# Decoder layer with paged attention, convolution, state-space branch and gated feed-forward

A Trainium2 kernel in Tile, and a series of changes to it. Each change is traced through the code, then its result is given.

The kernel runs one layer over 64 sample tokens and 256 prompt tokens, held with channels on partitions in `x0`. Each weight granule is loaded into `raw` and split into `hi` and `lo`, and `part` adds three matmuls per chunk into a PSUM tile: `hi` by `xh`, `hi` by `xl`, and `lo` by `xh`. The first four column blocks, the queries, accumulate into `kps[0]` to `kps[3]` chunk group by chunk group from regrouped granules kept in `first`. Side work such as `g_sqmm` and `g_dtmm` is written as generators, and `tick`, called inside `part`, advances each by one step. The framework orders instructions by the reads and writes of tiles in code order, and a tag's `bufs` limits how many of its tiles hold slots at once.

## The inputs

The reference program's inputs, by name, type and shape:

~~~text
x_prompt: float32 [1, 256, 2048]
x_sample: float32 [8, 8, 2048]
cache_k: float32 [1, 80, 128, 8, 64]
cache_v: float32 [1, 80, 128, 8, 64]
state_ssm: float32 [1, 8, 16, 64, 128]
state_ssd_conv: float32 [1, 8, 3, 1536]
state_conf_conv: float32 [1, 8, 30, 512]
state_ffn_conv: float32 [1, 8, 2, 5504]
page_table: int32 [8, 8]
norm_mix_g: float32 [1, 2048]
w_in: float32 [1, 2048, 5136]
att_logit_bias: float32 [1, 8]
att_norm_g: float32 [1, 512]
ssd_conv_w: float32 [1, 4, 1536]
ssd_conv_b: float32 [1, 1536]
ssd_dt_bias: float32 [1, 16]
ssd_a_log: float32 [1, 16]
ssd_d: float32 [1, 16]
ssd_norm_g: float32 [1, 1024]
conf_conv_w: float32 [1, 31, 512]
conf_conv_b: float32 [1, 512]
conf_ln_g: float32 [1, 512]
conf_ln_b: float32 [1, 512]
w_out: float32 [1, 2048, 2048]
norm_ffn_g: float32 [1, 2048]
w_up: float32 [1, 2048, 11008]
ffn_conv_w: float32 [1, 3, 5504]
ffn_conv_b: float32 [1, 5504]
w_down: float32 [1, 5504, 2048]
norm_final_g: float32 [2048]
~~~

## The kernel

This version passes the check below. Parts that the changes do not touch are left out, as marked.

~~~python
from contextlib import ExitStack
import numpy as np
import concourse.bass as bass
import concourse.bacc as bacc
import concourse.tile as tile
from concourse import mybir
from concourse.bass_utils import run_bass_kernel_spmd
F32 = mybir.dt.float32
F32R = mybir.dt.float32r
I32 = mybir.dt.int32
U32 = mybir.dt.uint32
AF = mybir.ActivationFunctionType
ALU = mybir.AluOpType
PSUM = bass.MemoryType.PSUM
P = 128
NT = 320
NS = 64
DM = 2048
KC = 16
FC = 43
EPS = 1e-6
NEG = -32768.0
RSQ0 = float(0x5F3759DF)
PAGES = 8
POOL = 80
RAWB, HIB, KVB = 4, 3, 2
GRP = [3, 8, 8, 8, 8, 8]
TT = [(0, 64), (64, 128), (192, 128)]
COLS = [("gffn", 16), ("gfin", 16), ("gatt", 4), ("sw", 48), ("sb", 12), ("sd", 8),
        ("gssd", 8), ("cw", 124), ("cb", 4), ("clg", 4), ("clb", 4), ("fw", 129), ("fb", 43),
        ("abias", 8), ("arow", 1), ("dtb", 16), ("alog", 16)]
COFF = {}
_o = 0
# ... lines 34 to 36 left out
NCOL = _o
def body(ctx, tc, a):
    nc = tc.nc
    V, S, T, G, D = nc.vector, nc.scalar, nc.tensor, nc.gpsimd, nc.sync
    def pool(name, bufs=1, space=None):
        if space is None:
            return ctx.enter_context(tc.tile_pool(name=name, bufs=bufs))
        return ctx.enter_context(tc.tile_pool(name=name, bufs=bufs, space=space))
    cp = pool("cp")
    wp = pool("wp")
    big = pool("big")
    rot = pool("rot")
    psm = pool("psm", 2, PSUM)
    psx = pool("psx", 4, PSUM)
    ones = cp.tile([P, P], F32, name="ones")
    nc.vector.memset(ones, 1.0)
    uid = [0]
    def nm(s):
        uid[0] += 1
        return f"{s}{uid[0]}"
    def mm(out, lhsT, rhs, start=False, stop=False):
        T.matmul(out, lhsT, rhs, start=start, stop=stop, skip_group_check=True)
    def tt(e, out, x, y, op):
        e.tensor_tensor(out=out, in0=x, in1=y, op=op)
    def stt(e, out, x, s, y, op0, op1):
        if e is G:
            assert op0 == ALU.mult and s == 1.0
            return tt(e, out, x, y, op1)
        e.scalar_tensor_tensor(out=out, in0=x, scalar=s, in1=y, op0=op0, op1=op1)
    def ts(e, out, x, s1, op0, s2=None, op1=None):
        if op1 is None:
            e.tensor_scalar(out, x, s1, None, op0=op0)
        else:
            e.tensor_scalar(out, x, s1, s2, op0=op0, op1=op1)
    def act(out, x, f, bias=0.0, scale=1.0):
        S.activation(out, x, f, bias=bias, scale=scale)
    def f32(x):
        return x.bitcast(F32)
    with tc.high_priority():
        warm = psx.tile([P, 512], F32, tag="mx", name="warm")
        for i in range(9):
            mm(warm[:, 0:P], ones, ones, start=True, stop=True)
    def t10(name, dt=F32):
        return big.tile([P, 8, NT], dt, tag="T10", name=name, bufs=8)
    x0 = [t10("x0a"), t10("x0b")]
    gm = cp.tile([P, KC], F32, name="gm")
    with tc.high_priority():
        D.dma_start(out=gm, in_=a["gm"])
    def xload(c, n):
        with tc.high_priority():
            D.dma_start(out=x0[c // 8][:, c % 8:c % 8 + n, :], in_=a["x"][:, c:c + n, :])
    with tc.high_priority():
        act(cp.tile([P, 1], F32, name="t0"), ones[:, 0:1], AF.Copy)
        raw0, lo0, hi0 = (wp.tile([P, 1024], F32 if n == "raw" else F32R, tag=n, name=nm(n), bufs=RAWB if n == "raw" else HIB)
                          for n in ("raw", "lo", "hi"))
        cut0 = [slice(0, 256), slice(256, 1024)]
        D.dma_start(out=raw0[:, cut0[0]], in_=a["w_in"][0, 0][:, cut0[0]])
        tc.keep_in_program_order(D.dma_start(out=x0[0][:, 0:1, :], in_=a["x"][:, 0:1, :]))
        tc.keep_in_program_order(D.dma_start(out=raw0[:, cut0[1]], in_=a["w_in"][0, 0][:, cut0[1]]))
        tc.keep_in_program_order(D.dma_start(out=x0[0][:, 1:2, :], in_=a["x"][:, 1:2, :]))
    cols = cp.tile([P, NCOL], F32, name="cols")
    def col(n, i=0, w=1):
        o = COFF[n][0]
        return cols[:, o + i:o + i + w]
    def wgran(src, nk, e=V):
        with tc.high_priority():
            raw = wp.tile([P, 1024], F32, tag="raw", name=nm("raw"), bufs=RAWB)
            lo = wp.tile([P, 1024], F32R, tag="lo", name=nm("lo"), bufs=HIB)
            hi = wp.tile([P, 1024], F32R, tag="hi", name=nm("hi"), bufs=HIB)
            n = nk * P
            D.dma_start(out=raw[:, :n], in_=src)
            act(hi[:, :n], raw[:, :n], AF.Copy)
            tt(e, lo[:, :n], raw[:, :n], f32(hi[:, :n]), ALU.subtract)
        return hi, lo, nk
    gens, done = [], []
    def spawn(g):
        gens.append(g)
        return g
    now = [0]
    def tick():
        now[0] += 1
        for g in list(gens):
            try:
                next(g)
            except StopIteration:
                gens.remove(g)
    def drain(*gs):
        while any(g in gens for g in gs):
            tick()
    def part(ps, gran, xh, xl, first, last):
        hi, lo, nk = gran
        for k in range(nk):
            h = hi[:, k * P:(k + 1) * P]
            l = lo[:, k * P:(k + 1) * P]
            mm(ps, h, xh[:, k, :], start=(first and k == 0))
            mm(ps, h, xl[:, k, :])
            mm(ps, l, xh[:, k, :], stop=(last and k == nk - 1))
            if k in (3, 7):
                tick()
    def mains(ps, parts):
        for i, (g, xh, xl) in enumerate(parts):
            part(ps, g, xh, xl, i == 0, i == len(parts) - 1)
    def pmain():
        return psm.tile([P, NT], F32, tag="mm", name=nm("mm"))
    def pmix(n=512):
        return psx.tile([P, n], F32, tag="mx", name=nm("mx"))
    def pav():
        return psx.tile([P, 512], F32, tag="av", name=nm("av"), bufs=2)
    def t320(n="t"):
        return rot.tile([P, NT], F32, tag="t320", name=nm(n), bufs=4)
    def rsq(ps, n, d, tag, wide=None):
# ... lines 148 to 150 left out
        else:
            v = rot.tile([P, n], F32, tag="rs_v" + tag, name=nm("v"))
            ri = rot.tile([P, n], I32, tag="rs_r" + tag, name=nm("r"))
            q = rot.tile([P, n], F32, tag="rs_q" + tag, name=nm("q"))
            r = ri.bitcast(F32)
        ts(V, v, ps, 1.0 / d, ALU.mult, EPS, ALU.add)
        V.tensor_scalar(ri, v.bitcast(I32), 1, None, op0=ALU.arith_shift_right)
        ts(V, ri, ri, -1.0, ALU.mult, RSQ0, ALU.add)
        for _ in range(3):
            tt(V, q, r, r, ALU.mult)
            stt(V, q, q, -0.5, v, ALU.mult, ALU.mult)
            stt(V, r, q, 1.5, r, ALU.add, ALU.mult)
        return r
    TS3 = [0, 64, 192]
    def tok_sum(ps, sq, start, stop):
        for i, t0 in enumerate(TS3):
            mm(ps[:, i:i + 1], sq[:, t0:t0 + P], one1, start=(start and i == 0), stop=stop)
    def tok_bcast(ps, r):
        for i, (t0, n) in enumerate(TT):
            mm(ps[:, t0:t0 + n], r[:, i:i + 1].to_broadcast([P, P]), ident[:, :n], start=(i == 0), stop=(i == 2))
    def c2(t, c):
        return t[c // 8][:, c % 8]
    def rms_sum(acc, n=1):
        ps = pmix()
        tok_sum(ps, acc, True, True)
        return rsq(ps[:, 0:3], 3, DM * n, "1")
    def rms_rows(r):
        pb = pmix()
        tok_bcast(pb, r)
        rb = rot.tile([P, NT], F32, tag="rb1", name=nm("rb"))
        V.tensor_copy(rb, pb[:, :NT])
        return rb
    xh = [t10("xha", F32R), t10("xhb", F32R)]
    xl = [t10("xla", F32R), t10("xlb", F32R)]
    def xsplit(c, n):
        with tc.high_priority():
            for c in range(c, c + n):
                act(c2(xh, c), c2(x0, c), AF.Copy, scale=gm[:, c:c + 1])
                stt(V, c2(xl, c), c2(x0, c), gm[:, c:c + 1], f32(c2(xh, c)), ALU.mult, ALU.subtract)
    first = []
    with tc.high_priority():
        act(hi0[:, cut0[0]], raw0[:, cut0[0]], AF.Copy)
        act(c2(xh, 0), c2(x0, 0), AF.Copy, scale=gm[:, 0:1])
        tt(V, lo0[:, cut0[0]], raw0[:, cut0[0]], f32(hi0[:, cut0[0]]), ALU.subtract)
        stt(V, c2(xl, 0), c2(x0, 0), gm[:, 0:1], f32(c2(xh, 0)), ALU.mult, ALU.subtract)
        act(c2(xh, 1), c2(x0, 1), AF.Copy, scale=gm[:, 1:2])
        act(hi0[:, cut0[1]], raw0[:, cut0[1]], AF.Copy)
        stt(V, c2(xl, 1), c2(x0, 1), gm[:, 1:2], f32(c2(xh, 1)), ALU.mult, ALU.subtract)
        tt(V, lo0[:, cut0[1]], raw0[:, cut0[1]], f32(hi0[:, cut0[1]]), ALU.subtract)
    first.append((hi0, lo0, 8))
    def wfirst(g):
        first.append(wgran(a["w_in"][g // 2, g % 2], 8))
    xload(2, 2)
    wfirst(1)
    xsplit(2, 2)
    wfirst(2)
    xload(4, 2)
    xsplit(4, 2)
    xload(6, 2)
    xsplit(6, 2)
    wfirst(3)
    xload(8, 4)
    xload(12, 4)
    sqt = [t10("sqa"), t10("sqb")]
    for c in range(8):
        act(c2(sqt, c), c2(x0, c), AF.Square)
    it_i = cp.tile([P, P], I32, tag="scr", name="it_i", bufs=1)
    G.iota(it_i, [[1, P]], base=0, channel_multiplier=0)
    itf = cp.tile([P, P], F32, name="itf")
    G.tensor_copy(itf, it_i)
    ip_i = cp.tile([P, 1], I32, name="ip_i")
    G.iota(ip_i, [[0, 1]], base=0, channel_multiplier=1)
    ipf = cp.tile([P, 1], F32, name="ipf")
    G.tensor_copy(ipf, ip_i)
    ident = cp.tile([P, P], F32, name="ident")
    ts(G, ident, itf, ipf, ALU.is_equal)
    identr = cp.tile([P, P], F32R, name="identr")
    ts(G, identr, itf, ipf, ALU.is_equal)
    triU = cp.tile([P, P], F32, name="triU")
    ts(G, triU, itf, ipf, ALU.is_ge)
    triS = cp.tile([P, P], F32, name="triS")
    ts(G, triS, itf, ipf, ALU.is_lt)
    mkP = cp.tile([P, P], F32R, name="mkP")
    ts(G, mkP, itf, ipf, ALU.is_ge, NEG, ALU.mult)
    mkD = cp.tile([P, P], F32R, name="mkD")
    ts(G, mkD, itf, ipf, ALU.is_lt, NEG, ALU.mult)
    one1 = ones[:, 0:1]
    zero1 = cp.tile([P, 1], F32, name="zero1")
    V.memset(zero1, 0.0)
    blk2 = cp.tile([P, 32], F32, name="blk2")
# ... lines 241 to 243 left out
    seqi = cp.tile([P, 1], I32, name="seqi")
    V.tensor_scalar(seqi, ip_i, 63, 3, op0=ALU.bitwise_and, op1=ALU.arith_shift_right)
    seqf = cp.tile([P, 1], F32, name="seqf")
    G.tensor_copy(seqf, seqi)
    smask2 = cp.tile([P, 8], F32, name="smask2")
    ts(G, smask2, itf[:, :8], seqf, ALU.is_equal)
    smask = smask2[:NS]
    same = cp.tile([NS, 8, 8], F32, name="same")
    G.tensor_copy(same, smask.unsqueeze(2).to_broadcast([NS, 8, 8]))
    samef = same.rearrange("p a b -> p (a b)")
    triU8 = cp.tile([NS, NS], F32, name="triU8")
    tt(G, triU8, triU[:NS, :NS], samef, ALU.mult)
    triS8 = cp.tile([NS, NS], F32, name="triS8")
    tt(G, triS8, triS[:NS, :NS], samef, ALU.mult)
    mk8 = cp.tile([P, NS], F32R, name="mk8")
    ts(G, mk8, itf[:, :NS], 0.0, ALU.mult)
    ts(G, mk8[:NS], triU8, 1.0, ALU.subtract, -NEG, ALU.mult)
    qi = cp.tile([P, 1], I32, name="qi")
    V.tensor_scalar(qi, ip_i, 7, None, op0=ALU.bitwise_and)
    qf = cp.tile([P, 1], F32, name="qf")
    G.tensor_copy(qf, qi)
    mkS = cp.tile([P, 8], F32, name="mkS")
    ts(G, mkS, itf[:, 0:8], qf, ALU.is_ge, NEG, ALU.mult)
    mod32 = cp.tile([P, 1], I32, name="mod32")
    V.tensor_scalar(mod32, ip_i, 31, None, op0=ALU.bitwise_and)
    modf = cp.tile([P, 1], F32, name="modf")
    G.tensor_copy(modf, mod32)
    sel16 = cp.tile([P, 16], F32, name="sel16")
    ts(G, sel16, itf[:, 0:16], modf, ALU.is_equal)
    onesr = cp.tile([P, P], F32R, name="onesr")
    half = cp.tile([P, P], F32R, name="half")
    hm2 = cp.tile([P, 8], F32, name="hm2")
    par_i = cp.tile([P, 2], I32, name="par_i")
    parf = cp.tile([P, 2], F32, name="parf")
    def g_ssdconst():
        ts(G, onesr, itf, 0.0, ALU.mult, 1.0, ALU.add)
        V.tensor_scalar(par_i[:, 0:1], ip_i, 1, None, op0=ALU.bitwise_and)
        V.tensor_scalar(par_i[:, 1:2], ip_i, 31, 1, op0=ALU.bitwise_and, op1=ALU.arith_shift_right)
        G.tensor_copy(parf, par_i)
        yield
        ts(G, half, itf, 64.0, ALU.is_ge, parf[:, 0:1], ALU.is_equal)
        ts(G, hm2, itf[:, :8], parf[:, 1:2], ALU.is_equal)
    blkT = cp.tile([P, 512], F32, name="blkT")
    def g_blkT():
        hd_i = blkT.bitcast(I32)
        G.iota(hd_i.rearrange("p (a b d) -> p a b d", a=4, b=2), [[32, 4], [1, 2], [0, 64]], base=0, channel_multiplier=0)
        yield
        V.tensor_copy(blkT, hd_i)
        ts(V, blkT, blkT, ipf, ALU.is_equal)
    wdt = cp.tile([P, KC, 32], F32, tag="scr", name="wdt", bufs=1)
    D.dma_start(out=wdt, in_=a["w_dt"])
    D.dma_start(out=cols, in_=a["cols"])
    tt(G, wdt, wdt, gm.unsqueeze(2).to_broadcast([P, KC, 32]), ALU.mult)
    pt = cp.tile([1, 64], I32, name="pt")
    D.dma_start(out=pt, in_=a["pt"])
    sst = cp.tile([P, 12, 8, 3], F32, name="sst")
    D.dma_start(out=sst, in_=a["sst"])
    sso = cp.tile([P, 12, 27], F32, name="sso")
    pq = pmix()
    def g_dtmm():
        yield
        for k in range(KC):
            q, j = k // 4, k % 4
            mm(pq[32 * j:32 * j + 32, :NT], wdt[:, k], c2(x0, k), start=(q == 0), stop=(q == 3))
    def s8(v):
        return v.rearrange("p (s t) -> p s t", s=8)
    def win(b):
        g0, g1 = [wgran(a["w_in"][b, kh], 8) for kh in range(2)]
        ps = pmain()
        mains(ps, [(g0, xh[0], xl[0]), (g1, xh[1], xl[1])])
        return ps
    def split(hi, lo, ch, src):
        act(hi[:, ch], src, AF.Copy)
        tt(V, lo[:, ch], src, f32(hi[:, ch]), ALU.subtract)
    def small(n, w=48):
        return rot.tile([P, w], F32, name=n)
# ... lines 320 to 322 left out
    acsr = rot.tile([P, NT], F32R, name="acsr")
    def g_dt():
        dq = t320("dq")
        V.tensor_copy(dq, pq[:, :NT])
        yield
        pdt = pmix()
        for i, t0 in enumerate(TS3):
            mm(pdt[:, 16 * i:16 * i + 16], dq[:, t0:t0 + P], sel16, start=(i == 0), stop=True)
        yield
        dx, de, ds2, dp, ea = (small(n) for n in ("dx", "de", "ds2", "dp", "ea"))
        for i in range(3):
            stt(V, dx[:, 16 * i:16 * i + 16], pdt[:, 16 * i:16 * i + 16], rt[:, i:i + 1], col("dtb", 0, 16), ALU.mult, ALU.add)
        act(de, dx, AF.Abs)
        act(de, de, AF.Exp, scale=-1.0)
        ts(V, dp, de, 2.0, ALU.add)
        V.reciprocal(dp, dp)
# ... lines 339 to 355 left out
        am = cp.tile([NS, 8, 16], F32, tag="scr", name="am", bufs=1)
# ... lines 357 to 364 left out
        for i in (1, 2):
            o = slice(16 * i, 16 * i + 16)
            mm(ps[:, 16 * i:16 * i + 16], triU, da[:, o])
            mm(ps[:, 48 + 16 * i:64 + 16 * i], triS, da[:, o])
        mm(ps[:, 112:240], ones[:NS], am, stop=True)
        yield
        for (r, o) in ((slice(0, NS), slice(0, 16)), (slice(0, P), slice(16, 48))):
            ts(V, nacs[r, o], ps[r, o], -1.0, ALU.mult)
            act(dec[r, o], ps[r, 48 + o.start:48 + o.stop], AF.Exp)
# ... lines 374 to 376 left out
        ps = pmix()
        for i, (t0, n) in enumerate(TT):
            mm(ps[:48, t0:t0 + n], d3[:n, i], triU8 if i == 0 else triU, start=(i == 0), stop=(i == 2))
        yield
        ah = rot.tile([P, NT], F32R, tag="t320", name="ah", bufs=4)[:48]
        act(ah, ps[:48, :NT], AF.Copy)
        ts(G, acsr, itf[:, 0:1].to_broadcast([P, NT]), 0.0, ALU.mult)
        act(acsr[:32], ps[:32, :NT], AF.Copy)
        tt(V, acsr[32:48], ps[32:48, :NT], f32(ah[32:]), ALU.subtract)
    actx = ExitStack()
    ap = actx.enter_context(tc.tile_pool(name="ap", bufs=1))
# ... lines 388 to 390 left out
    qpad = ap.tile([P, 4, 8, 32], F32, name="qpad")
    vtok = ap.tile([P, 3, 512], F32, name="vtok")
    wTm = ap.tile([P, 8, P], F32, name="wTm")
    G.memset(wTm[NS:], 0.0)
    ws = [ap.tile([P, NS], F32, name=f"ws{i}") for i in range(2)]
    arow = col("arow")
    nrow = ap.tile([P, 1], F32, name="nrow")
    ts(V, nrow, arow, -1.0, ALU.mult)
    nab = ap.tile([P, 8], F32, name="nab")
    ts(V, nab, col("abias", 0, 8), -1.0, ALU.mult)
    selfp = ap.tile([P, 8, 9], F32, name="selfp")
    V.memset(selfp, 1.0)
    car = ap.tile([P, 4], F32, name="car")
    cpair = ap.tile([P, 4], F32, name="cpair")
    rsel = ap.tile([P, 2], F32, name="rsel")
    ts(G, rsel[:, 1:2], modf, 16.0, ALU.is_ge)
    ts(G, rsel[:, 0:1], modf, 16.0, ALU.is_lt)
    def t384(tag):
        return ap.tile([P, 384], F32, tag=tag, name=nm(tag), bufs={"m": 5, "w": 3}[tag])
    def g_v(c, vch):
        yield
        D.dma_start(out=a["o_v"][:, c], in_=vch)
        pt3 = pmix()
        for i, t0 in enumerate(TS3):
            T.transpose(pt3[:, i * P:(i + 1) * P], vch[:, t0:t0 + P], ident)
        yield
        S.copy(vtok[:, :, c * P:(c + 1) * P], pt3[:, 0:3 * P].rearrange("p (i d) -> p i d", i=3))
    def keep(z, n, nb):
        m = t384("m")[:, 0:n]
        act(m, z, AF.Sigmoid, bias=nb, scale=-1.0)
        return m
    def take(z, n, b):
        w = t384("w")[:, 0:n]
        act(w, z, AF.Sigmoid, bias=b)
        return w
    def later(cum, m, n, init):
        V.tensor_tensor_scan(out=cum[:, ::-1], data0=m[:, ::-1], data1=zero1.to_broadcast([P, n]), initial=init,
                             op0=ALU.mult, op1=ALU.add)
    gv, g_s = [], []
    def g_self():
        zs = pmix()[:, 0:NS]
        for c in range(4):
            r = slice(32 * c, 32 * c + 32)
            for s in range(8):
                mm(zs[r, 8 * s:8 * s + 8], qpad[:, c, s], kT[:, c, 8 * s:8 * s + 8], start=(s == 0), stop=True)
# ... lines 436 to 455 left out
    def pages(pr, hf, after=None):
        pu = pt[0:1].rearrange("p (s g) -> p s g", s=8)[:, 2 * pr:2 * pr + 2, 2 * hf:2 * hf + 2]
        if after is not None:
            q = ap.tile([1, 2, 2], I32, tag="pu", name=nm("pu"), bufs=2)
            V.scalar_tensor_tensor(out=q, in0=after[0:1, 0:4].bitcast(I32).rearrange("p (s g) -> p s g", s=2), scalar=0, in1=pu,
                                   op0=ALU.bitwise_and, op1=ALU.bitwise_or)
            pu = q
        with tc.high_priority(offset=10 ** 7):
            return [D.value_load(pu[0:1, e, j:j + 1], min_val=0, max_val=POOL - 1) for e in range(2) for j in range(2)]
    def load(regs):
        t = ap.tile([P, 4, 1024], F32, tag="kv", name=nm("kv"), bufs=KVB)
        with tc.high_priority(offset=10 ** 7):
            for j, r in enumerate(regs):
                D.dma_start(out=t[:, j], in_=a["ckv"][bass.ds(r, 1)].rearrange("a p n -> (a p) n"))
        return t
    def worker(prs, t0, lag, cyc):
        units = [(pr, hf) for pr in prs for hf in (3, 2, 1, 0)]
        kv = load(pages(*units[0]))
        def until(t):
            while now[0] < t:
                yield
        for n, (pr, hf) in enumerate(units):
# ... lines 478 to 495 left out
            cum = ap.tile([P, 386], F32, tag="cum", name=nm("cum"), bufs=2)
# ... lines 497 to 525 left out
    nseq, gf = [0, 0], []
    def g_pofin(gr):
        tp = pmix()
        for i in range(2):
# ... lines 530 to 541 left out
    def g_prompt(c):
# ... lines 543 to 557 left out
        for m, w in mw:
            cum = ap.tile([P, 386], F32, tag="cum", name=nm("cum"), bufs=2)
# ... lines 560 to 578 left out
        yield
        while len(gv) < 4 or any(g in gens for g in gv):
            yield
        pv = pmix()
        for i, r in enumerate(rr):
            mm(pv[r, 0:2 * P], vtok[:, 1, (2 * c + i) * 64:(2 * c + i + 1) * 64], wTs[i][:, 0:2 * P], start=True)
        for i, r in enumerate(rr):
            mm(pv[r, P:2 * P], vtok[:, 2, (2 * c + i) * 64:(2 * c + i + 1) * 64], wTs[i][:, 2 * P:n], stop=True)
        for _ in range(2):
            yield
        S.copy(att[:, c, NS:], pv[:, 0:2 * P])
    def g_prompts():
        for c in range(4):
            yield from g_prompt(c)
        done.append("prompts")
    def g_attnorm():
        b = slice(0, NS)
        asq = t320("asq")[:, 0:256].rearrange("p (c t) -> p c t", c=4)
        act(asq, att[:, :, b], AF.Square)
        for _ in range(2):
            yield
        ps = pmix()
        for c in range(4):
            mm(ps[32 * c:32 * c + 32, :NS], blk2, asq[:, c], start=True, stop=True)
        ra = rsq(ps[:, 0:NS], NS, 64, "a")
        for _ in range(3):
            yield
        pb = pmix()
        for c in range(4):
            mm(pb[:, NS * c:NS * c + NS], blkT[:, c * P:(c + 1) * P], ra, start=(c == 0), stop=True)
        yield
        for c in range(4):
            stt(V, att[:, c, b], att[:, c, b], col("gatt", c), pb[:, NS * c:NS * c + NS], ALU.mult, ALU.mult)
    def g_attnorm_p():
        while "prompts" not in done:
            yield
        for _ in range(28):
            yield
        b = slice(NS, NT)
        sq = [t384("m")[:, 0:256] for _ in range(4)]
        for c in range(4):
            act(sq[c], att[:, c, b], AF.Square)
        for _ in range(4):
            yield
        ps = pmix()
        for c in range(4):
            mm(ps[32 * c:32 * c + 32, :256], blk2, sq[c], start=True, stop=True)
        v, ri, q = sq[0], sq[1], sq[2]
        r = ri
        ri = ri.bitcast(I32)
        ts(V, v, ps[:, 0:256], 1.0 / 64, ALU.mult, EPS, ALU.add)
        V.tensor_scalar(ri, v.bitcast(I32), 1, None, op0=ALU.arith_shift_right)
        ts(V, ri, ri, -1.0, ALU.mult, RSQ0, ALU.add)
        for _ in range(3):
            for _ in range(2):
                yield
            tt(V, q, r, r, ALU.mult)
            stt(V, q, q, -0.5, v, ALU.mult, ALU.mult)
            stt(V, r, q, 1.5, r, ALU.add, ALU.mult)
        for _ in range(5):
            yield
        for c in range(4):
            pb = pmix()
            mm(pb[:, :256], blkT[:, c * P:(c + 1) * P], r, start=True, stop=True)
            for _ in range(2):
                yield
            stt(V, att[:, c, b], att[:, c, b], col("gatt", c), pb[:, :256], ALU.mult, ALU.mult)
        done.append("attp")
    def g_att():
        g_s.append(spawn(g_self()))
        gp = spawn(g_prompts())
        spawn(g_attnorm_p())
        wk = [spawn(worker([0, 2], 35, 7, 13)), spawn(worker([1, 3], 42, 6, 13))]
        while gp in gens or any(w in gens for w in wk) or any(g in gens for g in gf):
            yield
        while "attp" not in done:
            yield
        done.append("att")
        yield from g_attnorm()
    kps = [pmain(), pmain(), pav()[:, :NT], pav()[:, :NT]]
    G.memset(qpad, 0.0)
    psq = pmix()
    def g_sqmm():
        for h in range(2):
            for _ in range(5 if h == 0 else 2):
                yield
            for k in range(8 * h, 8 * h + 8):
                q, j = k // 4, k % 4
                mm(psq[32 * j:32 * j + 32, :NT], ones[:, 0:32], c2(sqt, k), start=(q == 0), stop=(q == 3))
    for i, (k0, n) in enumerate(((0, 2), (2, 2), (4, 4), (8, 4), (12, 4))):
        if k0 == 8:
            for c in range(8, KC):
                act(c2(sqt, c), c2(x0, c), AF.Square)
            spawn(g_sqmm())
        for b in range(4):
            m = 8 // n
            if k0 == 4 and b == 2:
                xsplit(8, 4)
            if k0 == 8 and b == 0:
                xsplit(12, 4)
            g = i if n == 2 else 2 * i - 2 + b // 2
            if g >= len(first):
                wfirst(g)
            if n == 4 and b == 0:
                wfirst(g + 1) if g + 1 >= len(first) else None
            if k0 == 12 and b == 2:
                spawn(g_dtmm())
            hi, lo, _ = first[g]
            o = slice(b % m * n * P, (b % m + 1) * n * P)
            part(kps[b], (hi[:, o], lo[:, o], n), xh[k0 // 8][:, k0 % 8:k0 % 8 + n], xl[k0 // 8][:, k0 % 8:k0 % 8 + n], k0 == 0, k0 == 12)
            if k0 == 2:
                tick()
    def early(b, mid=None):
        ps = pmix()[:, :NT]
        part(ps, wgran(a["w_in"][b, 0], 8), xh[0], xl[0], True, False)
        r = mid() if mid else None
        part(ps, wgran(a["w_in"][b, 1], 8), xh[1], xl[1], False, True)
        kps.append(ps)
        return r
    def x_sum():
        s = t320("sqs")
        V.tensor_copy(s, psq[:, :NT])
        return rms_sum(s, 32)
    rt = early(4, x_sum)
    rb = early(5, lambda: rms_rows(rt))
    for c in range(4):
        with tc.high_priority():
            stt(V, qT[:, c], kps[c], 0.125, rb, ALU.mult, ALU.mult)
        for h in range(2):
            r = slice(64 * h, 64 * h + 64)
            for e in range(2):
                V.tensor_copy(qpad[r, c].rearrange("p (s e) k -> p s e k", e=2)[:, :, e, 16 * e + 8 * h:16 * e + 8 * h + 8],
                              s8(qT[r, c, 0:NS]).rearrange("p (s e) q -> p s e q", e=2)[:, :, e])
    for c in range(4):
        ps = kps[4 + c] if c < 2 else win(4 + c)
        with tc.high_priority():
            tt(V, kT[:, c], ps, rb, ALU.mult)
        D.dma_start(out=a["o_k"][:, c], in_=kT[:, c])
# ... lines 717 to 726 left out
    def g_conv():
        for c in range(4):
# ... lines 729 to 731 left out
            uh = rot.tile([P, 40, 38], F32, tag="uh", name=nm("uh"), bufs=1)
# ... lines 733 to 794 left out
    def glu(c):
        ps = win(28 + c)
        with tc.high_priority():
            tt(V, sg[:, c], ps, rb, ALU.mult)
        act(sg[:, c], sg[:, c], AF.Sigmoid)
        ps = win(24 + c)
        u1 = t320("u1")
        with tc.high_priority():
            tt(V, u1, ps, rb, ALU.mult)
        tt(V, up[:, c, 30:286], u1[:, NS:], sg[:, c, NS:], ALU.mult)
        tt(V, us[:, c], s8(u1[:, :NS]), s8(sg[:, c, :NS]), ALU.mult)
        uready.append(c)
# ... lines 807 to 822 left out
    bc4 = rot.tile([P, 4, NT], F32, name="bc4")
    def xs(j):
        return xs8[:, j] if j < 8 else bc4[:, j - 8]
    pres = [rot.tile([P, 40, 11], F32, name=f"pre{i}") for i in range(2)]
# ... lines 827 to 847 left out
    def xbc(j, n):
        pre = pres[n % 2]
        G.tensor_copy(pre[:, 0:8, 0:3], sst[:, j])
        ps = win(12 + n)
        with tc.high_priority():
            tt(V, pre[:, :, 3:11], ps.rearrange("p (g t) -> p g t", t=8), rb.rearrange("p (g t) -> p g t", t=8), ALU.mult)
        xg_.append(spawn(g_xbc(j, pre)))
# ... lines 855 to 858 left out
    def g_ssd():
# ... lines 860 to 863 left out
        xb = rot.tile([P, 40, 38], F32, tag="uh", name="xb", bufs=1).rearrange("p a b -> p (a b)")
# ... lines 865 to 869 left out
        sp_ = sctx.enter_context(tc.tile_pool(name="sp", bufs=1))
        Y = sp_.tile([P, 8, NT], F32, name="Y")
        spx["Y"] = Y
        btok = sp_.tile([P, 2, 256], F32, name="btok")
        cbm = [sp_.tile([NS, 2, NS], F32, name="cbm0"), sp_.tile([P, 2, P], F32, name="cbm1"), sp_.tile([P, 2, P], F32, name="cbm2")]
        def rows(t0, n, m, k, e=G):
            R = sp_.tile([P, 512], F32R, tag="R", name=nm("R"), bufs=2)
            tt(e, R.rearrange("p (h l) -> p h l", h=k), acsr[:, t0:t0 + n].bitcast(F32).unsqueeze(1).to_broadcast([P, k, n]),
               m.unsqueeze(2).to_broadcast([P, k, n]), ALU.mult)
            return R
# ... lines 880 to 895 left out
        def heads(v):
            return v.rearrange("p (h d) -> p h d", h=8)
        def over64(v, n):
            return v.unsqueeze(2).to_broadcast([n, 8, 64])
        def tokmajor(i, g):
            t0, n = TT[i]
            f = sp_.tile([P, 512], F32, tag="xf", name=f"xf{i}_{g}", bufs=6)
            if i:
                d = sp_.tile([P, 512], F32, tag="xd", name=f"xd{i}_{g}", bufs=3)
# ... lines 905 to 918 left out
        def prompt_state(g):
            yield from tokmajor(1, g)
            yield from tokmajor(2, g)
            yield
            S0[g] = sp_.tile([P, 512], F32, tag="S0", name=f"S0_{g}", bufs=2)
            ps = pmix()
            mm(ps, btok[:, 0, g * P:(g + 1) * P], xd[1, g], start=True, stop=True)
            for _ in range(2):
                yield
            S.copy(S0[g], ps)
            spawn(last_state(g))
        def last_state(g):
            so = sp_.tile([P, 512], F32, tag="xd", name=nm("so"), bufs=3)
            tt(G, heads(so), heads(S0[g]), over64(etp[:, 8 * g:8 * g + 8], P), ALU.mult)
            ps = pmix()
            mm(ps, btok[:, 1, g * P:(g + 1) * P], xd[2, g], start=True, stop=True)
            yield
            tt(V, so, so, ps, ALU.add)
            for _ in range(2):
                yield
            D.dma_start(out=a["o_sp"][:, 512 * g:512 * g + 512], in_=so)
            done.append(f"o{g}")
        def quad(qd):
            g = qd // 2
            py = pav()
            for i in (1, 2):
                t0, n = TT[i]
                R = rows(t0, n, sel16[:, 4 * qd:4 * qd + 4], 4)
# ... lines 947 to 951 left out
                if i == 2:
                    ce = sp_.tile([P, 4, P], F32, tag="E", name=nm("ce"), bufs=4)
# ... lines 954 to 956 left out
                E = sp_.tile([P, 4, P], F32, tag="E", name=nm("E"), bufs=4)
# ... lines 958 to 979 left out
        ee = sp_.tile([P, 512], F32, name="ee")
        ey = sp_.tile([P, 512], F32, name="ey")
        def states(g, b):
            hs = []
            for jj in range(4):
                h0 = sp_.tile([P, 512], F32, tag="h0", name=nm("h0"), bufs=4)
                with tc.high_priority():
                    D.dma_start(out=h0, in_=a["h0"][g, 4 * b + jj])
                hs.append(h0)
            return hs
        def sample_group(g):
            hs = states(g, 0)
            yield from tokmajor(0, g)
            R = rows(0, NS, sel16[:, 8 * g:8 * g + 8], 8)
# ... lines 994 to 999 left out
            E = sp_.tile([P, 4, P], F32, tag="E", name=nm("E"), bufs=4)
# ... lines 1001 to 1014 left out
            for b in range(2):
# ... lines 1016 to 1022 left out
                yo = sp_.tile([P, 4, P], F32, tag="E", name=nm("yo"), bufs=4).rearrange("p a b -> p (a b)")
# ... lines 1024 to 1035 left out
        R = rows(0, NS, hm2, 8, V)
# ... lines 1037 to 1042 left out
        def w1(g):
            for _ in range(10 * g):
                yield
            yield from prompt_state(g)
            yield from quad(2 * g)
            yield from quad(2 * g + 1)
            done.append(f"q{g}")
        def w2():
            for g in range(2):
                yield from sample_group(g)
                done.append(f"s{g}")
# ... lines 1054 to 1059 left out
    def zfin(j, ps):
        with tc.high_priority():
            tt(V, sz[:, j], ps, rb, ALU.mult)
# ... lines 1063 to 1076 left out
    def g_silu():
        for j in range(8):
            sgz = t320("sgz")
            act(sgz, sz[:, j], AF.Sigmoid)
            tt(G, sz[:, j], sz[:, j], sgz, ALU.mult)
            yield
# ... lines 1083 to 1085 left out
    def g_ynorm(g):
        while f"q{g}" not in done or f"s{g}" not in done or gz in gens:
            yield
        Y = spx["Y"]
# ... lines 1090 to 1134 left out
    fp = fctx.enter_context(tc.tile_pool(name="fp", bufs=1))
    h2h = [fp.tile([P, 8, NT], F32R, name=f"h2h{i}") for i in range(2)]
    h2l = [t10("h2la", F32R), t10("h2lb", F32R)]
    acc2 = t320("acc2")
    fst = fp.tile([P, FC, 8, 2], F32, name="fst")
# ... lines 1140 to 1157 left out
    fso = fp.tile([P, FC, 18], F32, name="fso")
    gpre = [fp.tile([P, 338], F32, name=f"gpre{i}") for i in range(3)]
    for pr in gpre:
        G.memset(pr[:, 80:82], 0.0)
    def upm(b, mid=None):
        grans = [wgran(a["w_up"][b, kh], 8) for kh in range(2)]
        ps = pmain()
        part(ps, grans[0], h2h[0], h2l[0], True, False)
        if mid:
            mid()
        part(ps, grans[1], h2h[1], h2l[1], False, True)
        return ps
    pre1 = []
    def upc(f, ab, i):
# ... lines 1172 to 1184 left out
        ac = fp.tile([P, NT], F32, tag="fac", name=nm("fac"), bufs=3)
# ... lines 1186 to 1197 left out
        av_ = fp.tile([P, NT], F32, tag="fav", name=nm("fav"), bufs=2)
# ... lines 1199 to 1204 left out
    def g_state():
        for g in range(2):
            for k in range(2):
                ss = [2 * k, 4 + 2 * k, 2 * k + 1, 5 + 2 * k]
                bm = fp.tile([P, P], F32, tag="bm", name=nm("bm"), bufs=2)
                hs = []
                for i, s in enumerate(ss):
                    r = slice(32 * i, 32 * i + 32)
                    ts(G, bm[r], spx["bS"][r, g], smask2[r, s:s + 1], ALU.mult)
                    h0 = fp.tile([P, 512], F32, tag="h0", name=nm("h0"), bufs=6)
# ... lines 1215 to 1278 left out
    tt(V, q, y, y, ALU.mult)
    stt(V, q, q, -0.5, v, ALU.mult, ALU.mult)
    stt(V, r3, q, 1.5, y, ALU.add, ALU.mult)
    pb = pmix()
    tok_bcast(pb, r3)
    for c, n in ((0, 1), (1, 1), (2, 2), (4, 4), (8, 4), (12, 4)):
        xx = x2[c // 8][:, c % 8:c % 8 + n]
        for h in range(0, n, 2):
            m_ = min(2, n)
            x_ = xx[:, h:h + m_]
            tt(V, x_, x_, pb[:, :NT].unsqueeze(1).to_broadcast([P, m_, NT]), ALU.mult)
        D.dma_start(out=a["o_y"][:, c:c + n], in_=xx)
    fctx.close()
OUTS = [("o_y", (P, KC, NT)), ("o_k", (P, 4, NT)), ("o_v", (P, 4, NT)), ("o_sp", (P, 1024)), ("o_ss", (2, 8, P, 512)),
        ("o_sc", (P, 12, 27)), ("o_cp", (P, 4, 30)), ("o_cs", (P, 4, 8, 30)), ("o_fc", (P, FC, 18))]
def chan(v):
    v = np.asarray(v)
    n = v.shape[-1] // P
    return np.moveaxis(v.reshape(v.shape[:-1] + (n, P)), -1, 0)
def blocks(w, kh):
    k, n = w.shape
    return np.ascontiguousarray(w.reshape(kh, k // kh // P, P, n // P, P).transpose(3, 0, 2, 1, 4)).reshape(n // P, kh, P, -1)
def kernel(**inputs):
    i = {k: np.asarray(v) for k, v in inputs.items()}
    A = {}
    x = np.concatenate([i["x_sample"].reshape(NS, DM), i["x_prompt"].reshape(256, DM)], 0)
    A["x"] = x.T.reshape(KC, P, NT).transpose(1, 0, 2)
    w = i["w_in"][0]
    A["w_in"] = blocks(np.concatenate([w[:, 0:1536], w[:, 2560:4096], w[:, 4112:5136], w[:, 1536:2560]], 1), 2)
    sel = [8, 9, 10, 11, 0, 1, 2, 3, 4, 5, 6, 7]
    wb = A["w_in"]
    w4 = wb[0:4].reshape(4, 2, P, 8, P).transpose(2, 1, 3, 0, 4).reshape(P, KC, 4, P)
    gr = [w4[:, k:k + 2] for k in (0, 2)] + [w4[:, k:k + 4, b:b + 2] for k in (4, 8, 12) for b in (0, 2)]
    w4 = np.stack([v.transpose(0, 2, 1, 3).reshape(P, 1024) for v in gr]).reshape(4, 2, P, 1024)
    A["w_in"] = np.concatenate([w4, wb[4:12], wb[12:24][sel], wb[24:40]], 0)
    A["w_dt"] = np.pad(w[:, 4096:4112].reshape(KC, P, 16).transpose(1, 0, 2), ((0, 0), (0, 0), (0, 16)))
    wo = i["w_out"][0]
    A["w_out"] = blocks(np.concatenate([wo[0:512], wo[1536:2048], wo[512:1536]], 0), 2)
    A["w_up"] = blocks(i["w_up"][0], 2)
    wd = i["w_down"][0]
    A["w_dn"] = blocks(wd[384:], 5).transpose(1, 0, 2, 3)
    A["w_dl"] = blocks(wd[:384], 1)[:, 0]
    A["ckv"] = np.concatenate([i["cache_k"][0].reshape(POOL, P, 4, 2, 64).transpose(0, 3, 4, 2, 1).reshape(POOL, P, 512),
                               i["cache_v"][0].reshape(POOL, P, 512)], 2)
    A["h0"] = i["state_ssm"][0].reshape(8, 2, 512, P).transpose(1, 0, 3, 2)
    A["sst"] = chan(i["state_ssd_conv"][0]).transpose(0, 3, 1, 2)
    A["cst"] = chan(i["state_conf_conv"][0]).transpose(0, 3, 1, 2)
    A["fst"] = chan(i["state_ffn_conv"][0]).transpose(0, 3, 1, 2)
    A["pt"] = i["page_table"].reshape(1, 64)
    def cw(v):
        return chan(v).transpose(0, 2, 1).reshape(P, -1)
    def row(v):
        return np.broadcast_to(v.reshape(1, -1), (P, v.size))
    A["gm"] = chan(i["norm_mix_g"][0])
    c = {"gffn": chan(i["norm_ffn_g"][0]), "gfin": chan(i["norm_final_g"]),
         "gatt": chan(i["att_norm_g"][0]), "sw": cw(i["ssd_conv_w"][0]), "sb": chan(i["ssd_conv_b"][0]),
         "sd": chan(np.repeat(i["ssd_d"][0], 64)), "gssd": chan(i["ssd_norm_g"][0]), "cw": cw(i["conf_conv_w"][0]),
         "cb": chan(i["conf_conv_b"][0]), "clg": chan(i["conf_ln_g"][0]), "clb": chan(i["conf_ln_b"][0]),
         "fw": cw(i["ffn_conv_w"][0]), "fb": chan(i["ffn_conv_b"][0]), "abias": row(i["att_logit_bias"][0]),
         "arow": np.broadcast_to(i["att_logit_bias"][0].reshape(4, 1, 2, 1), (4, 2, 2, 8)).reshape(P, 1),
         "dtb": row(i["ssd_dt_bias"][0]), "alog": row(i["ssd_a_log"][0])}
    A["cols"] = np.concatenate([c[n] for n, _ in COLS], 1)
    A = {k: np.ascontiguousarray(v) for k, v in A.items()}
    nc = bacc.Bacc("TRN2", target_bir_lowering=False, num_devices=1, dynamic_dma_scratch_size=1024)
    aps = {}
    for n, v in A.items():
        aps[n] = nc.dram_tensor("in_" + n, v.shape, mybir.dt.from_np(v.dtype), kind="ExternalInput").ap()
    for n, s in OUTS:
        aps[n] = nc.dram_tensor(n, s, F32, kind="ExternalOutput").ap()
    with tile.TileContext(nc) as tc:
        with ExitStack() as ctx:
            body(ctx, tc, aps)
    r = run_bass_kernel_spmd(nc, [{"in_" + n: v for n, v in A.items()}], core_ids=[0]).results[0]
    def toks(o, n):
        t = np.asarray(o).transpose(2, 1, 0).reshape(NT, n)
        return np.ascontiguousarray(t[NS:]), np.ascontiguousarray(t[:NS])
# ... lines 1355 to 1357 left out
    def rows(o):
        o = np.asarray(o)
        return np.ascontiguousarray(np.moveaxis(o, 0, -1))
# ... lines 1361 to 1376 left out
~~~

## The check

Each version is built for the chip and then run in the instruction-level simulator with its race detector on. The run must end, and the outputs must be finite and agree with the reference within bounds. A version can fail by a data race (a PSUM bank conflict among them), a semaphore race, a deadlock, NaN or inf, wrong values, a read of memory that it has not written, or a refusal by the build. The simulator fills memory that was never written with NaN and refuses most reads of bytes that still belong to an earlier tile. Tile gives a tile its slot at its first write; tiles of one tag take their slots in the order in which the code first writes them, while other ready work may be reordered; a deadlock over slots is found when the kernel is built.

## Change 1, to the kernel above

~~~diff
--- before.py
+++ after.py
@@ -57,19 +57,19 @@
     def mm(out, lhsT, rhs, start=False, stop=False):
         T.matmul(out, lhsT, rhs, start=start, stop=stop, skip_group_check=True)
     def tt(e, out, x, y, op):
-        e.tensor_tensor(out=out, in0=x, in1=y, op=op)
+        return e.tensor_tensor(out=out, in0=x, in1=y, op=op)
     def stt(e, out, x, s, y, op0, op1):
         if e is G:
             assert op0 == ALU.mult and s == 1.0
             return tt(e, out, x, y, op1)
-        e.scalar_tensor_tensor(out=out, in0=x, scalar=s, in1=y, op0=op0, op1=op1)
+        return e.scalar_tensor_tensor(out=out, in0=x, scalar=s, in1=y, op0=op0, op1=op1)
     def ts(e, out, x, s1, op0, s2=None, op1=None):
         if op1 is None:
             e.tensor_scalar(out, x, s1, None, op0=op0)
         else:
             e.tensor_scalar(out, x, s1, s2, op0=op0, op1=op1)
     def act(out, x, f, bias=0.0, scale=1.0):
-        S.activation(out, x, f, bias=bias, scale=scale)
+        return S.activation(out, x, f, bias=bias, scale=scale)
     def f32(x):
         return x.bitcast(F32)
     with tc.high_priority():
@@ -82,9 +82,12 @@
     gm = cp.tile([P, KC], F32, name="gm")
     with tc.high_priority():
         D.dma_start(out=gm, in_=a["gm"])
+    head = [True]
+    def pin(i):
+        return tc.keep_in_program_order(i) if head[0] else i
     def xload(c, n):
         with tc.high_priority():
-            D.dma_start(out=x0[c // 8][:, c % 8:c % 8 + n, :], in_=a["x"][:, c:c + n, :])
+            pin(D.dma_start(out=x0[c // 8][:, c % 8:c % 8 + n, :], in_=a["x"][:, c:c + n, :]))
     with tc.high_priority():
         act(cp.tile([P, 1], F32, name="t0"), ones[:, 0:1], AF.Copy)
         raw0, lo0, hi0 = (wp.tile([P, 1024], F32 if n == "raw" else F32R, tag=n, name=nm(n), bufs=RAWB if n == "raw" else HIB)
@@ -185,18 +188,18 @@
     def xsplit(c, n):
         with tc.high_priority():
             for c in range(c, c + n):
-                act(c2(xh, c), c2(x0, c), AF.Copy, scale=gm[:, c:c + 1])
-                stt(V, c2(xl, c), c2(x0, c), gm[:, c:c + 1], f32(c2(xh, c)), ALU.mult, ALU.subtract)
+                pin(act(c2(xh, c), c2(x0, c), AF.Copy, scale=gm[:, c:c + 1]))
+                pin(stt(V, c2(xl, c), c2(x0, c), gm[:, c:c + 1], f32(c2(xh, c)), ALU.mult, ALU.subtract))
     first = []
     with tc.high_priority():
-        act(hi0[:, cut0[0]], raw0[:, cut0[0]], AF.Copy)
-        act(c2(xh, 0), c2(x0, 0), AF.Copy, scale=gm[:, 0:1])
-        tt(V, lo0[:, cut0[0]], raw0[:, cut0[0]], f32(hi0[:, cut0[0]]), ALU.subtract)
-        stt(V, c2(xl, 0), c2(x0, 0), gm[:, 0:1], f32(c2(xh, 0)), ALU.mult, ALU.subtract)
-        act(c2(xh, 1), c2(x0, 1), AF.Copy, scale=gm[:, 1:2])
-        act(hi0[:, cut0[1]], raw0[:, cut0[1]], AF.Copy)
-        stt(V, c2(xl, 1), c2(x0, 1), gm[:, 1:2], f32(c2(xh, 1)), ALU.mult, ALU.subtract)
-        tt(V, lo0[:, cut0[1]], raw0[:, cut0[1]], f32(hi0[:, cut0[1]]), ALU.subtract)
+        pin(act(hi0[:, cut0[0]], raw0[:, cut0[0]], AF.Copy))
+        pin(act(c2(xh, 0), c2(x0, 0), AF.Copy, scale=gm[:, 0:1]))
+        pin(tt(V, lo0[:, cut0[0]], raw0[:, cut0[0]], f32(hi0[:, cut0[0]]), ALU.subtract))
+        pin(stt(V, c2(xl, 0), c2(x0, 0), gm[:, 0:1], f32(c2(xh, 0)), ALU.mult, ALU.subtract))
+        pin(act(c2(xh, 1), c2(x0, 1), AF.Copy, scale=gm[:, 1:2]))
+        pin(act(hi0[:, cut0[1]], raw0[:, cut0[1]], AF.Copy))
+        pin(stt(V, c2(xl, 1), c2(x0, 1), gm[:, 1:2], f32(c2(xh, 1)), ALU.mult, ALU.subtract))
+        pin(tt(V, lo0[:, cut0[1]], raw0[:, cut0[1]], f32(hi0[:, cut0[1]]), ALU.subtract))
     first.append((hi0, lo0, 8))
     def wfirst(g):
         first.append(wgran(a["w_in"][g // 2, g % 2], 8))
@@ -212,8 +215,6 @@
     xload(8, 4)
     xload(12, 4)
     sqt = [t10("sqa"), t10("sqb")]
-    for c in range(8):
-        act(c2(sqt, c), c2(x0, c), AF.Square)
     it_i = cp.tile([P, P], I32, tag="scr", name="it_i", bufs=1)
     G.iota(it_i, [[1, P]], base=0, channel_multiplier=0)
     itf = cp.tile([P, P], F32, name="itf")
@@ -291,13 +292,8 @@
         V.tensor_copy(blkT, hd_i)
         ts(V, blkT, blkT, ipf, ALU.is_equal)
     wdt = cp.tile([P, KC, 32], F32, tag="scr", name="wdt", bufs=1)
-    D.dma_start(out=wdt, in_=a["w_dt"])
-    D.dma_start(out=cols, in_=a["cols"])
-    tt(G, wdt, wdt, gm.unsqueeze(2).to_broadcast([P, KC, 32]), ALU.mult)
     pt = cp.tile([1, 64], I32, name="pt")
-    D.dma_start(out=pt, in_=a["pt"])
     sst = cp.tile([P, 12, 8, 3], F32, name="sst")
-    D.dma_start(out=sst, in_=a["sst"])
     sso = cp.tile([P, 12, 27], F32, name="sso")
     pq = pmix()
     def g_dtmm():
@@ -395,9 +391,7 @@
     ws = [ap.tile([P, NS], F32, name=f"ws{i}") for i in range(2)]
     arow = col("arow")
     nrow = ap.tile([P, 1], F32, name="nrow")
-    ts(V, nrow, arow, -1.0, ALU.mult)
     nab = ap.tile([P, 8], F32, name="nab")
-    ts(V, nab, col("abias", 0, 8), -1.0, ALU.mult)
     selfp = ap.tile([P, 8, 9], F32, name="selfp")
     V.memset(selfp, 1.0)
     car = ap.tile([P, 4], F32, name="car")
@@ -667,15 +661,20 @@
                 mm(psq[32 * j:32 * j + 32, :NT], ones[:, 0:32], c2(sqt, k), start=(q == 0), stop=(q == 3))
     for i, (k0, n) in enumerate(((0, 2), (2, 2), (4, 4), (8, 4), (12, 4))):
         if k0 == 8:
-            for c in range(8, KC):
-                act(c2(sqt, c), c2(x0, c), AF.Square)
             spawn(g_sqmm())
+        if k0 == 8:
+            for t_, n_ in ((wdt, "w_dt"), (cols, "cols"), (pt, "pt"), (sst, "sst")):
+                pin(D.dma_start(out=t_, in_=a[n_]))
+            tt(G, wdt, wdt, gm.unsqueeze(2).to_broadcast([P, KC, 32]), ALU.mult)
         for b in range(4):
             m = 8 // n
+            if k0 == 4 and b == 0:
+                xsplit(8, 4)
             if k0 == 4 and b == 2:
-                xsplit(8, 4)
+                xsplit(12, 4)
             if k0 == 8 and b == 0:
-                xsplit(12, 4)
+                for c in range(KC):
+                    act(c2(sqt, c), c2(x0, c), AF.Square)
             g = i if n == 2 else 2 * i - 2 + b // 2
             if g >= len(first):
                 wfirst(g)
@@ -688,6 +687,9 @@
             part(kps[b], (hi[:, o], lo[:, o], n), xh[k0 // 8][:, k0 % 8:k0 % 8 + n], xl[k0 // 8][:, k0 % 8:k0 % 8 + n], k0 == 0, k0 == 12)
             if k0 == 2:
                 tick()
+    head[0] = False
+    ts(V, nrow, arow, -1.0, ALU.mult)
+    ts(V, nab, col("abias", 0, 8), -1.0, ALU.mult)
     def early(b, mid=None):
         ps = pmix()[:, :NT]
         part(ps, wgran(a["w_in"][b, 0], 8), xh[0], xl[0], True, False)
~~~

The change pins the opening loads and splits in program order and moves the loads of `wdt`, `cols`, `pt` and `sst`, the squares and `nrow` and `nab` later, and two `xsplit` calls earlier. Two things are to be checked: whether every reader of `wdt`, `cols`, `pt` and `sst` comes after its load in the code, and whether `sqt` is written before `g_sqmm` reads it.

The four loads now stand at the top of the `k0 == 8` pass, with `tt(G, wdt, wdt, ...)` behind them. `g_dtmm`, which reads `wdt`, is spawned at `k0 == 12`, `b == 2`. `nrow` and `nab` read `cols` after the loop. `g_dt` uses `col("dtb", 0, 16)` with `rt`, and `xbc` reads `sst` before a multiply by `rb`; both names are bound by `early`, after the loop. `pages` reads `pt` for a `worker` spawned behind `g_self`, whose first matmuls read `kT`, written after the loop. Each of these readers follows its load, and the framework orders them so. By its own operands and slots, none of the pinned instructions waits for a matmul or for anything pinned behind it, so the pins likely do not block.

`spawn` only appends to `gens`; a generator moves in `tick`. `g_sqmm` yields five times first, and a four-chunk `part` ticks once. The loop squaring all `KC` chunks stands before the first `part` of the `k0 == 8` pass, whose four parts give ticks 1 to 4. Chunks 0 to 7 are read at tick 6 and chunks 8 to 15 at tick 8, both in the `k0 == 12` pass, so `sqt` is complete.

Verdict: it passes the check.

Result: the version passed the check.

## Change 2, on top of change 1

~~~diff
--- before.py
+++ after.py
@@ -93,7 +93,7 @@
         raw0, lo0, hi0 = (wp.tile([P, 1024], F32 if n == "raw" else F32R, tag=n, name=nm(n), bufs=RAWB if n == "raw" else HIB)
                           for n in ("raw", "lo", "hi"))
         cut0 = [slice(0, 256), slice(256, 1024)]
-        D.dma_start(out=raw0[:, cut0[0]], in_=a["w_in"][0, 0][:, cut0[0]])
+        pin(D.dma_start(out=raw0[:, cut0[0]], in_=a["w_in"][0, 0][:, cut0[0]]))
         tc.keep_in_program_order(D.dma_start(out=x0[0][:, 0:1, :], in_=a["x"][:, 0:1, :]))
         tc.keep_in_program_order(D.dma_start(out=raw0[:, cut0[1]], in_=a["w_in"][0, 0][:, cut0[1]]))
         tc.keep_in_program_order(D.dma_start(out=x0[0][:, 1:2, :], in_=a["x"][:, 1:2, :]))
@@ -107,9 +107,9 @@
             lo = wp.tile([P, 1024], F32R, tag="lo", name=nm("lo"), bufs=HIB)
             hi = wp.tile([P, 1024], F32R, tag="hi", name=nm("hi"), bufs=HIB)
             n = nk * P
-            D.dma_start(out=raw[:, :n], in_=src)
-            act(hi[:, :n], raw[:, :n], AF.Copy)
-            tt(e, lo[:, :n], raw[:, :n], f32(hi[:, :n]), ALU.subtract)
+            pin(D.dma_start(out=raw[:, :n], in_=src))
+            pin(act(hi[:, :n], raw[:, :n], AF.Copy))
+            pin(tt(e, lo[:, :n], raw[:, :n], f32(hi[:, :n]), ALU.subtract))
         return hi, lo, nk
     gens, done = [], []
     def spawn(g):
@@ -215,6 +215,8 @@
     xload(8, 4)
     xload(12, 4)
     sqt = [t10("sqa"), t10("sqb")]
+    for c in range(8):
+        act(c2(sqt, c), c2(x0, c), AF.Square)
     it_i = cp.tile([P, P], I32, tag="scr", name="it_i", bufs=1)
     G.iota(it_i, [[1, P]], base=0, channel_multiplier=0)
     itf = cp.tile([P, P], F32, name="itf")
~~~

The change also pins the first weight load and the load, copy and subtract of `wgran` while `head[0]` is true, and squares chunks 0 to 7 into `sqt` early as well. Two things are to be checked: whether the pinned order lets each `raw`, `lo` and `hi` slot be released before its next writer, and whether `sqt` holds the right squares when `g_sqmm` reads it.

With `HIB` at 3, the pinned `hi` and `lo` writers of granule g need the slots of granule g - 3. Granule 3 waits for granule 0, read at `k0 == 0`, which needs chunks 0 and 1, split earlier. Granule 4 waits for the `k0 == 2` pass. Granules 5 and 6 wait for granules 2 and 3, read at `k0 == 4`. Granule 7 waits for granule 4, read at `k0 == 8` for `b` 0 and 1, with chunks 8 to 11 split by the pinned `xsplit(8, 4)` above. A `raw` slot of the four is freed by the copy and subtract of granule g - 4, pinned earlier too. Every matmul that a pinned writer waits for has its inputs before that writer in the code, so even a single order over all pinned instructions closes no circle.

The early loop writes chunks 0 to 7 of `sqt` from `x0`. The loop over `KC` at `k0 == 8`, `b == 0` writes all sixteen from the same loaded `x0`, so the values are equal. `g_sqmm` moves only in `tick`; after five yields it reads chunks 0 to 7 at tick 6, in the `k0 == 12` pass, behind both loops.

Verdict: it passes the check.

Result: the version passed the check.

## Change 3, on top of change 2

~~~diff
--- before.py
+++ after.py
@@ -215,8 +215,6 @@
     xload(8, 4)
     xload(12, 4)
     sqt = [t10("sqa"), t10("sqb")]
-    for c in range(8):
-        act(c2(sqt, c), c2(x0, c), AF.Square)
     it_i = cp.tile([P, P], I32, tag="scr", name="it_i", bufs=1)
     G.iota(it_i, [[1, P]], base=0, channel_multiplier=0)
     itf = cp.tile([P, P], F32, name="itf")
~~~

The change removes the early loop that squares chunks 0 to 7 into `sqt`, leaving the loop over all `KC` chunks at `k0 == 8`. Two things are to be checked: whether every chunk of `sqt` is written before `g_sqmm` reads it, and whether the `T10` tiles still get their slots when `sqa` is first written at the later place.

`for c in range(KC): act(c2(sqt, c), c2(x0, c), AF.Square)` stands at `k0 == 8`, `b == 0`, ahead of that pass's first `part`. `spawn(g_sqmm())` is a few lines higher, but it only appends the generator to `gens`. Its five leading yields use up five ticks. The four-chunk parts tick once each, at `k == 3`, so the `k0 == 8` pass gives ticks 1 to 4 and the `k0 == 12` pass ticks 5 to 8. Chunks 0 to 7 are read at tick 6 and, after two more yields, chunks 8 to 15 at tick 8. All sixteen squares are written above both reads.

`t10` gives the tag `T10` eight slots. The calls printed before the loop are `x0a`, `x0b`, `xha`, `xhb`, `xla`, `xlb`, `sqa` and `sqb`, which makes eight tiles. Each has a slot without waiting for a release, so the later first write of `sqa` blocks nobody; `sqb` already had its first write in that same loop. `h2la` and `h2lb` are created far behind it and queue for released slots after the squares.

Verdict: it passes the check.

Result: the version passed the check.

## Change 4, on top of change 2

~~~diff
--- before.py
+++ after.py
@@ -215,8 +215,6 @@
     xload(8, 4)
     xload(12, 4)
     sqt = [t10("sqa"), t10("sqb")]
-    for c in range(8):
-        act(c2(sqt, c), c2(x0, c), AF.Square)
     it_i = cp.tile([P, P], I32, tag="scr", name="it_i", bufs=1)
     G.iota(it_i, [[1, P]], base=0, channel_multiplier=0)
     itf = cp.tile([P, P], F32, name="itf")
@@ -294,8 +292,13 @@
         V.tensor_copy(blkT, hd_i)
         ts(V, blkT, blkT, ipf, ALU.is_equal)
     wdt = cp.tile([P, KC, 32], F32, tag="scr", name="wdt", bufs=1)
+    D.dma_start(out=wdt, in_=a["w_dt"])
+    D.dma_start(out=cols, in_=a["cols"])
+    tt(G, wdt, wdt, gm.unsqueeze(2).to_broadcast([P, KC, 32]), ALU.mult)
     pt = cp.tile([1, 64], I32, name="pt")
+    D.dma_start(out=pt, in_=a["pt"])
     sst = cp.tile([P, 12, 8, 3], F32, name="sst")
+    D.dma_start(out=sst, in_=a["sst"])
     sso = cp.tile([P, 12, 27], F32, name="sso")
     pq = pmix()
     def g_dtmm():
@@ -393,7 +396,9 @@
     ws = [ap.tile([P, NS], F32, name=f"ws{i}") for i in range(2)]
     arow = col("arow")
     nrow = ap.tile([P, 1], F32, name="nrow")
+    ts(V, nrow, arow, -1.0, ALU.mult)
     nab = ap.tile([P, 8], F32, name="nab")
+    ts(V, nab, col("abias", 0, 8), -1.0, ALU.mult)
     selfp = ap.tile([P, 8, 9], F32, name="selfp")
     V.memset(selfp, 1.0)
     car = ap.tile([P, 4], F32, name="car")
~~~

The change removes the early squares and adds early loads of `wdt`, `cols`, `pt` and `sst`, an early scaling of `wdt` and early `nrow` and `nab`, keeping the later copies. Two things are to be checked: whether `wdt` carries the factor `gm` exactly once when `g_dtmm` reads it, and whether the pinned reloads can wait for earlier readers without blocking the pinned loads behind them.

`wdt` is loaded early and scaled by `tt(G, wdt, wdt, gm..., ALU.mult)`. At `k0 == 8` the pinned load writes the whole of `wdt` again from `a["w_dt"]`, and the second `tt(G, ...)` scales that fresh copy. The framework keeps load, scale, load, scale in code order because each touches the same tile. `g_dtmm` is spawned at `k0 == 12`, `b == 2`, so it reads weights carrying `gm` once.

The pinned reload of `wdt` waits for the first scaling, which needs the early load and `gm`, both unpinned and earlier. The reload of `cols` waits for the early `nrow` and `nab`, which need only the early load of `cols`. The early `wdt` takes the one `scr` slot after `G.tensor_copy(itf, it_i)` has read `it_i`. None of these waits for `wfirst(4)` or anything else pinned behind the reloads, so the line of pinned loads moves on. `nrow` and `nab` are computed again after the loop from equal values. `sqt` is still filled by the `KC` loop at `k0 == 8`, before `g_sqmm` reads it at ticks 6 and 8.

Verdict: it passes the check.

Result: the version passed the check.

## Change 5, on top of change 2

~~~diff
--- before.py
+++ after.py
@@ -393,7 +393,9 @@
     ws = [ap.tile([P, NS], F32, name=f"ws{i}") for i in range(2)]
     arow = col("arow")
     nrow = ap.tile([P, 1], F32, name="nrow")
+    ts(V, nrow, arow, -1.0, ALU.mult)
     nab = ap.tile([P, 8], F32, name="nab")
+    ts(V, nab, col("abias", 0, 8), -1.0, ALU.mult)
     selfp = ap.tile([P, 8, 9], F32, name="selfp")
     V.memset(selfp, 1.0)
     car = ap.tile([P, 4], F32, name="car")
@@ -663,6 +665,8 @@
                 mm(psq[32 * j:32 * j + 32, :NT], ones[:, 0:32], c2(sqt, k), start=(q == 0), stop=(q == 3))
     for i, (k0, n) in enumerate(((0, 2), (2, 2), (4, 4), (8, 4), (12, 4))):
         if k0 == 8:
+            for c in range(8, KC):
+                act(c2(sqt, c), c2(x0, c), AF.Square)
             spawn(g_sqmm())
         if k0 == 8:
             for t_, n_ in ((wdt, "w_dt"), (cols, "cols"), (pt, "pt"), (sst, "sst")):
@@ -690,8 +694,6 @@
             if k0 == 2:
                 tick()
     head[0] = False
-    ts(V, nrow, arow, -1.0, ALU.mult)
-    ts(V, nab, col("abias", 0, 8), -1.0, ALU.mult)
     def early(b, mid=None):
         ps = pmix()[:, :NT]
         part(ps, wgran(a["w_in"][b, 0], 8), xh[0], xl[0], True, False)
~~~

The change moves the computation of `nrow` and `nab` back to their declarations and adds a second squaring of chunks 8 to 15 into `sqt` before `g_sqmm` is spawned. Two things are to be checked: whether `sqt` holds the final squares when `g_sqmm` reads it, and whether `cols` has been loaded when `nrow` and `nab` are computed from it.

Chunks 0 to 7 of `sqt` are squared early, chunks 8 to 15 just before `spawn(g_sqmm())`, and all `KC` chunks once more at `b == 0` of the `k0 == 8` pass. All take the same `x0`, so the values agree. `g_sqmm` spends its first five ticks on yields and reads at ticks 6 and 8, in the `k0 == 12` pass, behind every square. That place holds.

`cols` is written by one printed line, the pinned `D.dma_start(out=t_, in_=a[n_])` at `k0 == 8`; the version it starts from has no earlier load. `arow = col("arow")` is only a slice of `cols`. `ts(V, nrow, arow, -1.0, ALU.mult)` now stands at the declaration of `nrow`, before `kps` is even created. Dependencies follow code order, so this read waits for no writer; instead the later load must wait for the read.

The VectorE instruction thus reads a column of `cols` that nothing has written, and `nab` behind it would read eight more. The computation after `head[0] = False` is gone, so on a chip too `nrow` and `nab` would be computed from whatever the bytes held.

Verdict: it reads memory that it has not written, or goes out of bounds.

Result: the version read memory that it had not written, or went out of bounds.

~~~text
RuntimeError: Attempt to read data for sbuf tensor cols_98 (id: 14) accessed memory that's uninitialized
~~~
